# A change to a kernel

A Trainium2 kernel in raw Bass. Each change is traced through the code before it is run; then its result is given, and at the end why.

## The inputs

From the reference program:

~~~python
D_MODEL = 1024
BATCH = 1
SEQ = 256
DEPTH = 2
N_MIXERS = 2
N_RWKV_LAYERS = (DEPTH + 1) // 2
N_SB_LAYERS = DEPTH // 2
HEAD_DIM = 64
N_HEADS = D_MODEL // HEAD_DIM
D_DECAY_LORA = 64
D_AAA_LORA = 64
D_GATE_LORA = 128
N_TOKEN_SHIFT_MIX = 6
LNX_EPS = 64e-5
Q_BLOCK = 128
N_EXPERTS = 64
TOP_K = 8
D_EXPERT = D_MODEL // 4
D_SHARED = D_MODEL // 4
ROUTED_SCALE = 2.5
EXPERT_BLOCK = 128
RMS_EPS = 1e-6
N_ADA = 6
kernel_name = 'hybrid_rwkv7_stickbreak_moe_block'
_drawn_inputs = setup_inputs
def setup_inputs(seed: int = 0) -> dict:
    key = jax.random.key(seed)
    ks = iter(jax.random.split(key, 48))
    nrm = lambda shape, s: jax.random.normal(next(ks), shape, jnp.float32) * s
    D, NR, NS, L = D_MODEL, N_RWKV_LAYERS, N_SB_LAYERS, DEPTH
    E, F, FS = N_EXPERTS, D_EXPERT, D_SHARED
    inv = lambda n: float(n) ** -0.5
    return {
        'x': nrm((BATCH, SEQ, D), 1.0),
        'c': nrm((BATCH, D), 1.0),
        'ada_w': nrm((L, D, N_ADA * D), 0.5 * inv(D)),
        'ada_b': nrm((L, N_ADA * D), 0.02),
        'norm_pre_mix': 1.0 + nrm((L, D), 0.05),
        'norm_post_mix': 1.0 + nrm((L, D), 0.05),
        'norm_pre_ffn': 1.0 + nrm((L, D), 0.05),
        'norm_post_ffn': 1.0 + nrm((L, D), 0.05),
        'rwkv_mu': jax.random.uniform(next(ks), (NR, N_TOKEN_SHIFT_MIX, D), jnp.float32),
        'rwkv_w_rkv': nrm((NR, 3, D, D), inv(D)),
        'rwkv_w_w1': nrm((NR, D, D_DECAY_LORA), inv(D)),
        'rwkv_w_w2': nrm((NR, D_DECAY_LORA, D), 0.5 * inv(D_DECAY_LORA)),
        'rwkv_w0': jax.random.uniform(next(ks), (NR, D), jnp.float32, -6.0, -1.0),
        'rwkv_w_a1': nrm((NR, D, D_AAA_LORA), inv(D)),
        'rwkv_w_a2': nrm((NR, D_AAA_LORA, D), 0.5 * inv(D_AAA_LORA)),
        'rwkv_a0': nrm((NR, D), 0.1),
        'rwkv_w_g1': nrm((NR, D, D_GATE_LORA), inv(D)),
        'rwkv_w_g2': nrm((NR, D_GATE_LORA, D), inv(D_GATE_LORA)),
        'rwkv_k_k': 0.85 + nrm((NR, D), 0.05),
        'rwkv_k_a': 1.0 + nrm((NR, D), 0.05),
        'rwkv_r_k': nrm((NR, N_HEADS, HEAD_DIM), 0.1),
        'rwkv_lnx_g': 1.0 + nrm((NR, D), 0.05),
        'rwkv_lnx_b': nrm((NR, D), 0.01),
        'rwkv_w_o': nrm((NR, D, D), inv(D)),
        'sb_w_qkv': nrm((NS, D, 3 * D), inv(D)),
        'sb_w_o': nrm((NS, D, D), inv(D)),
        'moe_w_router': nrm((L, D, E), inv(D)),
        'moe_router_bias': nrm((L, E), 0.01),
        'moe_w_gate': nrm((L, E, D, F), inv(D)),
        'moe_w_up': nrm((L, E, D, F), inv(D)),
        'moe_w_down': nrm((L, E, F, D), inv(F)),
        'moe_ws_gate': nrm((L, D, FS), inv(D)),
        'moe_ws_up': nrm((L, D, FS), inv(D)),
        'moe_ws_down': nrm((L, FS, D), inv(FS)),
    }
def setup_inputs(seed=0):
    import zlib
    import numpy as np
    out = dict(_drawn_inputs(seed))
    spreads = {}
    factors = {'rwkv_lnx_b': 2.943}
    for name, (base, spread) in spreads.items():
        noise = np.random.default_rng([zlib.crc32(name.encode()), seed]).standard_normal(out[name].shape)
        drawn = base * np.exp(spread * noise) if base else spread * noise
        out[name] = __import__('jax').numpy.asarray(drawn.astype(out[name].dtype))
    for name, factor in factors.items():
        out[name] = (out[name] * factor).astype(out[name].dtype)
    return out
~~~

## The kernel

This version passes the check below. Parts that the changes do not touch are left out, as marked.

~~~python
from contextlib import ExitStack
import math
import concourse.bass as bass
from concourse import mybir
F32 = mybir.dt.float32
BF16 = mybir.dt.bfloat16
I32 = mybir.dt.int32
F32R = mybir.dt.float32r
ALU = mybir.AluOpType
ACT = mybir.ActivationFunctionType
AX = mybir.AxisListType
P = 128
STOP = 4
def hybrid_trunk(nc, a, out):
    _, S, D = a["x"].shape
    TT = S // P
    KC = D // P
    HD = a["rwkv_r_k"].shape[2]
    H = D // HD
    FC = D // P
# ... lines 21 to 24 left out
    NB = 512
    HB = D // NB
# ... lines 27 to 41 left out
    NADA = a["ada_w"].shape[2] // NB
    assert TT == 2 and KC == 8 and HD == 64 and F == 256 and NADA == 12
    with ExitStack() as ctx:
        def sb(name, shape):
            return ctx.enter_context(nc.sbuf_tensor(name, shape, F32))
        def sem(name):
            return ctx.enter_context(nc.semaphore(name))
        PS = ctx.enter_context(nc.psum_tensor("PS", [P, 8, NB], F32))
        x = sb("x", [P, TT, D])
        mt = sb("mt", [P, 5, D])
# ... lines 52 to 56 left out
        fromj = sb("fromj", [P, P])
        ones = sb("ones", [P, P])
        halves = sb("halves", [P, 2])
        sel = sb("sel", [P, 2 * NADA])
# ... lines 61 to 67 stand in the diff
        rstd = sb("rstd", [P, 8, TT])
        eps = sb("eps", [P, 1])
        hs = sb("hs", [P, 4, TT * H])
        bonus = sb("bonus", [P, TT * H])
        edec = sb("edec", [P, FC])
# ... lines 73 to 84 left out
        def at(kib, *dims):
            n = 1
            for d in dims:
                n *= d
            v = arena[:, int(kib * 256):int(kib * 256) + n]
            names = "abcd"[:len(dims)]
            if len(dims) == 1:
                return v
            return v.rearrange(f"p ({' '.join(names)}) -> p {' '.join(names)}", **dict(zip(names, dims)))
# ... lines 94 to 102 left out
        ART = at(48, FC, TT, 2, P)
        bT, kT = at(64, FC, S), at(72, FC, S)
        eX, eY = at(80, TT, D), at(88, TT, D)
        sq_kk, prod_k = at(64, TT, D), at(112, TT, D)
        home = {0: at(0, KC, NB), 1: at(24, KC, NB), 2: at(48, KC, NB), 3: at(96, KC, NB), 4: at(80, KC, NB)}
# ... lines 108 to 112 left out
        U = at(42, 2, NB)
        S0T = at(46, FC, HD)
        acc = at(152, 2, NB)
# ... lines 116 to 118 left out
        SK = [v.rearrange("p (f q c) -> p f q c", f=2, q=2) for v in (mt[:, 2, :], mt[:, 1, :], at(96, D), at(100, D), at(64, D), at(68, D), hT_flat[:, 0:D], hT_flat[:, D:2 * D])]
# ... lines 120 to 122 left out
        qkT = at(120, 2 * FC, S)
        zsb = [at(136, 4, 384), at(142, 4, 384), at(40, 4, 384), at(108, 4, 384)]
        spb = [at(148, 4, 384), mt[:, 0:2, :].rearrange("p a b -> p (a b)")[:, 0:1536].rearrange("p (a b) -> p a b", a=4), at(64, 4, 384), at(96, 4, 384)]
# ... lines 126 to 135 left out
        cols0 = mt[:, 1, 0:3 * KC].rearrange("p (n k) -> p n k", n=3)
# ... lines 137 to 157 left out
        zmask = mt[:, 1, NB:NB + 384]
# ... lines 159 to 163 left out
        mod_dram = nc.dram_tensor("mod_rows", [2 * NADA, NB], F32, kind="Internal").ap()
        ring_in = [sem(f"ring_in{i}") for i in range(5)]
        ring2_in = [sem(f"ring2_in{i}") for i in range(4)]
        down_in = [[sem(f"down_in{l}_{i}") for i in range(4)] for l in range(2)]
        moe_sems = [{n: sem(f"{n}{l}") for n in ("pick_ok", "gather_mm", "xg_act", "xg_dve", "pickT_mm", "pickT_ok", "gslot_ok", "gateup_mm", "sg_ok", "hidp_ok",
                                                 "hidpT_mm", "hidT2_ok", "y_mm", "yhi_ok", "ylo_ok")} for l in range(2)]
        hb_ok = sem("hb_ok"); hhi_ok = sem("hhi_ok"); hmid_ok = sem("hmid_ok"); hr_ok = sem("hr_ok"); mask_ok = sem("mask_ok"); pos_mm = sem("pos_mm"); flag_ok = sem("flag_ok"); below_ok = sem("below_ok"); rank_mm = sem("rank_mm"); idx_mm = sem("idx_mm"); hit_ok = sem("hit_ok")
        list_mm = sem("list_mm"); list_ok = sem("list_ok")
        x_in = sem("x_in"); router_in = sem("router_in"); ccol_in = sem("ccol_in"); adab_in = sem("adab_in"); small_in = sem("small_in"); lora_in = sem("lora_in"); rows_in = sem("rows_in")
        mpost_in = sem("mpost_in"); lnx_in = sem("lnx_in")
        const_ok = sem("const_ok"); pool_step = sem("pool_step"); crep_ok = sem("crep_ok");
        ada_mm = sem("ada_mm"); ada_part = sem("ada_part"); ada_row_mm = sem("ada_row_mm"); ada_row = sem("ada_row"); sum_ok = sem("sum_ok")
        mod_stored = [sem("mod_stored0"), sem("mod_stored1")]
        y_ok = sem("y_ok"); sqy_ok = sem("sqy_ok"); gy_ok = sem("gy_ok"); ssy_ok = sem("ssy_ok"); x_tile = sem("x_tile"); ssx_ok = sem("ssx_ok"); root_ok = sem("root_ok"); xp_act = sem("xp_act"); xp_dve = sem("xp_dve")
        cols_in = [sem(f"cols_in{s}") for s in range(1, STOP)]; cols0_ok = sem("cols0_ok")
        h_ready = sem("h_ready"); h_half = sem("h_half")
        tr_mm = sem("tr_mm"); tr_act = sem("tr_act"); tr_dve = sem("tr_dve")
        xs_ready = sem("xs_ready"); lora1_mm = sem("lora1_mm"); lora1_ok = sem("lora1_ok")
        lora2_mm = sem("lora2_mm"); lora2_ok = sem("lora2_ok")
        proj_mm = sem("proj_mm"); out_mm = sem("out_mm"); proj_ok = sem("proj_ok")
        cum_mm = sem("cum_mm"); decay_ok = sem("decay_ok"); var_ready = sem("var_ready"); std_ok = sem("std_ok")
# ... lines 185 to 191 stand in the diff
        gu_mm = sem("gu_mm"); silu_ok = sem("silu_ok"); hid_ok = sem("hid_ok"); hidT_mm = sem("hidT_mm"); hidT_ok = sem("hidT_ok"); down_mm = sem("down_mm")
        dve_step = sem("dve_step"); act_step = sem("act_step"); x_out = sem("x_out")
        def stored(i):
            return 16 * ((i - 4) // 2 + 1)
        x_d = a["x"].rearrange("b (t p) d -> p (b t) d", p=P)
        out_d = out.rearrange("b (t p) d -> p (b t) d", p=P)
        def tile_of(w, block):
            return w.rearrange("(p k) n -> p k n", k=KC)[:, :, block * NB:(block + 1) * NB]
        def row_on_all(v, n):
            return v.rearrange("(o n) -> o n", o=1).broadcast_to([P, n])
        ring, arrivals = [], [0] * 5
# ... lines 203 to 211 left out
                    (base[:, 2 * half:], down.rearrange("(p c) d -> p (c d)", c=FK))]
        ada_at, proj_at = {}, {}
        def ada_block(i, s, *free):
            ada_at[i] = ring_item(s, [(home[s], tile_of(a["ada_w"][i // NADA], i % NADA))], list(free))
# ... lines 216 to 223 stand in the diff
            ada_block(i, i)
        ada3_at = [ring_item(s, [(by_parity(home[3])[:, :, j, :], by_parity(tile_of(a["ada_w"][0], 3))[:, :, j, :])], []) for j, s in enumerate((3, 4))]
        low_rank_at = len(ring)
        rkv_block(0, 0, (ada_mm, 1))
        ada_block(4, 2, (ada_mm, 3))
        rkv_block(1, 1, (ada_mm, 2))
        ada_block(5, 3, (ada_mm, 4))
        rows_at = len(ring)
        ada_block(6, 4, (lora2_mm, 6))
        rkv_block(2, 2, (sum_ok, 1))
        ada_block(7, 0, (proj_mm, 1))
        ada_block(8, 4, (sum_ok, 3))
        rkv_block(3, 1, (proj_mm, 2))
        rkv_block(4, 0, (sum_ok, 4))
        ada_block(9, 2, (proj_mm, 3))
        rkv_block(5, 1, (proj_mm, 4))
# ... lines 240 to 249 stand in the diff
            return TOPS + SMALL + n, TOPS + 2 * n, TOPS + 2 * n + 1, n
        UNITS = TT
        base_in = {0: list(arrivals)}
# ... lines 253 to 255 left out
        for j, s in enumerate(qslots):
            free = [] if j < 4 else [(proj_mm, 6 + j - 4 + 1)]
            proj_at[8 + j] = ring_item(s, [(slot(s, KC, NB), tile_of(a["sb_w_qkv"][0], j))], free)
        for j, s in enumerate((1, 2)):
            proj_at[14 + j] = ring_item(s, [(slot(s, KC, NB), tile_of(a["sb_w_o"][0], j))], [(proj_mm, 6 + 2 + j + 1)])
# ... lines 261 to 263 left out
        def _(sp):
# ... lines 265 to 270 left out
            def moe(layer):
# ... lines 272 to 294 left out
                def load_listed(e, n, gateup_free, down_free):
                    sp.wait_ge(gateup_mm, gateup_free)
                    for m in range(len(e)):
                        expert_at_register(e[m], (first + 1 + n + m) % 4, slice(0, 2), arrive)
                    sp.wait_ge(y_mm, down_free)
                    for m in range(len(e)):
                        expert_at_register(e[m], (first + 1 + n + m) % 4, slice(2, 3), arrive_down)
# ... lines 302 to 352 left out
        def _(pool):
# ... lines 354 to 365 left out
            g.affine_select(out=sel[:], in_=sel[:], compare_op=ALU.not_equal, fill=1.0, base=-BIAS0, pattern=[[-1, 2 * NADA]], channel_multiplier=1).then_inc(const_ok, 1)
            link(g.memset(ones[:], 1.0))
# ... lines 368 to 379 left out
            g.affine_select(out=fromj[:], in_=ones[:], compare_op=ALU.is_ge, fill=0.0, base=0, pattern=[[-1, P]], channel_multiplier=1).then_inc(const_ok, 1)
            pool.dma_start(mu[:], a["rwkv_mu"][0].rearrange("n (p k) -> p n k", k=KC)).then_inc(small_in, 16)
            pool.dma_start(cols0[:, 2, :], a["norm_pre_mix"][0].rearrange("(p k) -> p k", k=KC)).then_inc(small_in, 16)
            def load_post(s):
                l, off = s // 2, NADA // 2 * (s % 2) + NADA * (s // 2)
                gain = "norm_post_mix" if s % 2 == 0 else "norm_post_ffn"
                pool.wait_ge(mod_stored[1], stored(off + 5))
                pool.wait_ge(mod_stored[0], stored(off + 4))
                flat = mod_dram.rearrange("a b -> (a b)")
                pool.dma_start(mt[:, 3, :], row_on_all(flat[(off + 4) * NB:(off + 6) * NB], D)).then_inc(mpost_in, 16)
                pool.dma_start(mt[:, 4, :], row_on_all(a[gain][l], D)).then_inc(mpost_in, 16)
            pool.wait_ge(xs_ready, KC)
            pool.dma_start(mt[:, 0, :], row_on_all(a["rwkv_lnx_g"][0], D)).then_inc(lnx_in, 16)
            pool.wait_ge(ada_row_mm, 4)
            g.memset(apart[0:BIAS0], 0.0).then_inc(apart_zero, 1)
# ... lines 395 to 400 left out
            for fc in range(FC):
                pool.wait_ge(arb_copy, fc + 1)
                part = ARB4[:, :, 2 * fc:2 * fc + 2, :]
                g.affine_select(out=part, in_=part, compare_op=ALU.is_ge, fill=0.0, base=0, pattern=[[0, TT], [0, 2], [1, P]], channel_multiplier=-1).then_inc(arb_ok, 1)
            for n in range(FC):
# ... lines 406 to 413 stand in the diff
            flat = mod_dram.rearrange("a b -> (a b)")
            for s in range(1, STOP):
                off = NADA // 2 * (s % 2) + NADA * (s // 2)
                gain = "norm_pre_mix" if s % 2 == 0 else "norm_pre_ffn"
                for n in range(2):
                    pool.dma_start(cols[:, s - 1, n, :], flat[(off + 2 * n) * NB:(off + 2 * n + 2) * NB].rearrange("(p k) -> p k", k=KC)).then_inc(cols_in[s - 1], 16)
# ... lines 420 to 428 left out
        def _(pe):
            mm = nc.tensor.matmul
            first_bank = (7, 0)
            def first_products(i):
                for sl, v in ((ada_at[i],) if i < 3 else (ada3_at[0],)):
                    pe.wait_ge(ring_in[sl], v)
                if i >= 2:
                    pe.wait_ge(ada_part, i - 1)
                w = home[i]
# ... lines 438 to 442 left out
                last.then_inc(ada_mm, 1)
            def first_rows(i):
                pe.wait_ge(ada_part, i + 1)
                half = slice(64 * (i % 2), 64 * (i % 2) + 64)
                part = (apart, apart2)[i % 2]
                for k in range(KC):
                    c = KC * (i // 2) + k
                    last = mm(PS[half, 6, c:c + 1], part[0:APN, k:NB:KC], sel[0:APN, i:i + 1], start=(c == 0), stop=True, skip_group_check=True)
                last.then_inc(ada_row_mm, 1)
            def ada(i):
                s, v = ada_at[i]
                if i not in VEC_ADA:
                    pe.wait_ge(ring_in[s], v)
                if i >= 6:
# ... lines 457 to 465 stand in the diff
                for q in range(4):
                    last = mm(PS[32 * q:32 * q + 1, bank, 0:P], sel[0:APN, i:i + 1], apart[0:APN, q * P:(q + 1) * P], start=False, stop=True, skip_group_check=True)
                last.then_inc(ada_mm, 1)
# ... lines 469 to 497 left out
            def proj_tile(n, t, bank):
                s, v = proj_at[n]
                pe.wait_ge(ring2_in[s], v)
                for k in range(KC):
                    last = mm(PS[:, bank, :], hTsrc(k, t), slot(s, KC, NB)[:, k, :], start=(k == 0), stop=(k == KC - 1))
                return last
            def proj(n, src, banks, free):
# ... lines 505 to 508 left out
                w = slot(s, KC, NB)
# ... lines 510 to 575 left out
            for fc in range(FC):
# ... lines 577 to 579 left out
            ada(4)
            ada(5)
            proj(1, xs_of(3), (2, 3), [])
            ada(6)
            ada(7)
            pe.wait_ge(decay_ok, 1)
            pe.wait_ge(ada_row, 4)
# ... lines 587 to 590 left out
            ada(8)
            pe.wait_ge(ada_row, 5)
# ... lines 593 to 595 left out
            ada(9)
# ... lines 597 to 601 left out
            for fc in range(FC):
                if fc >= 3:
                    pe.wait_ge(sb_ok, fc - 2)
                for t in range(TT):
                    for p in range(2):
                        last = mm(PS[:, 2 * (fc % 3) + p, t * 256:(t + 1) * 256], bT[64 * p:64 * p + 64, fc, t * P:(t + 1) * P],
                                  ART[64 * p:64 * p + 64, fc, t, :, :], start=(t == 0), stop=(t == 1), skip_group_check=True)
                last.then_inc(sb_mm, 1)
            FP = FC // 2
            def score_k(t, j):
                n, b = FP * t + j, 2 * (j % 2)
                if n < 2:
                    pe.wait_ge(sb_ok, FC - 1 + n)
                else:
                    pe.wait_ge(sk_copy, n - 1)
                for f in range(2):
                    fc = 2 * j + f
                    for p in range(2):
                        last = mm(PS[:, b + p, f * 256:(f + 1) * 256], kT[64 * p:64 * p + 64, fc, t * P:(t + 1) * P],
                                  ART[64 * p:64 * p + 64, fc, t, :, :], start=(f == 0), stop=True, skip_group_check=True)
                last.then_inc(sk_mm, 1)
            def score_v(t, j):
                n = FP * t + j
                pe.wait_ge(sk_ok, n + 1)
                for f in range(2):
                    fc = 2 * j + f
                    for p in range(2):
                        rhs = v_[:, t, head(fc, p) * HD:(head(fc, p) + 1) * HD]
                        mm(PS[:, p, fc * HD:(fc + 1) * HD], SK[n][:, f, p, 0:P], rhs, start=(fc == 0), stop=False, skip_group_check=True)
                        last = mm(PS[:, 4 + p, fc * HD:(fc + 1) * HD], SK[n][:, f, p, P:2 * P], rhs, start=(fc == 0), stop=False, skip_group_check=True)
                last.then_inc(xo_mm, 1)
            for j in range(FP):
                score_k(0, j)
            pe.wait_ge(xs_ready, KC * 6)
            proj(4, hTsrc, (4, 5), [])
            proj(5, hTsrc, (6, 7), [(ada_row, 6)])
# ... lines 638 to 643 stand in the diff
                else:
                    pe.wait_ge(o_ok, 1)
# ... lines 646 to 657 stand in the diff
                    pe.wait_ge(sk_copy, FC)
                    pe.wait_ge(tb_ok, 1)
                for i in range(4):
# ... lines 661 to 686 stand in the diff
                last.then_inc(o_mm, 1)
                if t == 0:
                    for fc in range(FC):
                        for p in range(2):
                            cols = slice(head(fc, p) * HD, (head(fc, p) + 1) * HD)
                            mm(PS[64 * p:64 * p + 64, 2, fc * HD:(fc + 1) * HD], a_[:, 0, cols], U[:, p, fc * HD:(fc + 1) * HD], start=(fc == 0), stop=False, skip_group_check=True)
                            last = mm(PS[64 * p:64 * p + 64, 2, fc * HD:(fc + 1) * HD], k_[:, 0, cols], v_[:, 0, cols], start=False, stop=True, skip_group_check=True)
                    last.then_inc(st_mm, 1)
                for m in SOLVE_ADA[t][5]:
                    ada(m)
            def out_tile(n, t_set, t, j):
                sl, v = proj_at[n + j]
                pe.wait_ge((ring_in if n < 8 else ring2_in)[sl], v)
                turned_tile(t_set, t)
                for k in range(KC):
                    last = mm(PS[:, 2 * t + j, :], hTsrc(k, t), slot(sl, KC, NB)[:, k, :], start=(k == 0), stop=(k == KC - 1))
# ... lines 703 to 706 left out
            pe.wait_ge(o_ok, 2)
# ... lines 708 to 714 left out
            def moe(layer, t_set):
# ... lines 716 to 749 left out
                mm(PS[:, 7, 2 * E:3 * E], ones[:], mask[:, 0, :], start=False, stop=True, skip_group_check=True)
# ... lines 751 to 786 left out
                def ranks():
                    pe.wait_ge(below_ok, layer + 1)
                    mm(PS[:, 6, 0:E], ones[0:E, :], below, start=True, stop=True, skip_group_check=True)
                    mm(PS[0:E, 6, E:E + 1], below, ones[0:E, 0:1], start=False, stop=True, skip_group_check=True).then_inc(rank_mm, 1)
                def window_numbers():
                    pe.wait_ge(flag_ok, layer + 1)
                    mm(PS[0:E, 6, 2 * E:2 * E + NW], upto[0:E, 0, 0:E], efl[:, 0, :], start=False, stop=False, skip_group_check=True)
                    mm(PS[0:E, 6, 2 * E:2 * E + NW], ones[0:E, 0:E], efl[:, 1, :], start=False, stop=True, skip_group_check=True).then_inc(idx_mm, 1)
                def list_rows():
# ... lines 796 to 800 left out
                    mm(PS[0:1, 7, RANKED + 2 * LIST:RANKED + 2 * LIST + NW], ones[0:E, 0:1], efl[:, 0, :], start=False, stop=True, skip_group_check=True).then_inc(list_mm, 1)
# ... lines 802 to 813 left out
                def step(g, q, parts=PAIR, follow=PAIR, final=False):
# ... lines 815 to 881 left out
            if STOP >= 3:
# ... lines 883 to 905 left out
                def v_half(b, t):
# ... lines 907 to 911 left out
                    for k in range(KC):
                        last = mm(PS[:, 6 + t, :], hTsrc(k, t), slot(s, KC, NB)[:, k, :], start=(k == 0), stop=(k == KC - 1))
                    last.then_inc(v_mm, 1)
                def tail_sums(g, half):
# ... lines 916 to 918 left out
                    for j in (2 * half, 2 * half + 1):
                        mm(PS[:, 4 + j % 2, 0:384], fromj[:], spb[g][:, j, :], start=True, stop=False, skip_group_check=True)
                        last = mm(PS[:, 4 + j % 2, P:S], ones[:], spb[g][:, j, S:384], start=False, stop=True, skip_group_check=True)
                    last.then_inc(rc_mm, 1)
                def weigh_v(g):
# ... lines 924 to 927 left out
                    for j in range(4):
                        hd = 4 * g + j
                        w, c = spb[g][:, j, :], j * P
                        v0, v1 = (qkv[:, t, 2 * D + hd * HD:2 * D + (hd + 1) * HD] for t in range(TT))
                        mm(PS[:, g, c:c + HD], w[:, 0:P], v0, start=(j == 0), stop=True, skip_group_check=True)
                        mm(PS[:, g, c + HD:c + P], w[:, P:2 * P], v0, start=False, stop=False, skip_group_check=True)
                        last = mm(PS[:, g, c + HD:c + P], w[:, 2 * P:384], v1, start=False, stop=True, skip_group_check=True)
# ... lines 935 to 964 left out
        def _(act):
# ... lines 966 to 971 left out
            def copy(out_, in_):
                return fn(out_, in_, ACT.Copy)
            def first_ada(i):
                act.wait_ge(ada_mm, i + 1)
                if i >= 2:
                    act.wait_ge(ada_row_mm, i - 1)
# ... lines 978 to 988 stand in the diff
                act.wait_ge(sqy_ok, 2 * s + (TT - t if at_once else t + 1))
                fn(ms[:, 2 * s + 1, t:t + 1], ss[:, 2 * s + 1, t:t + 1], ACT.Sqrt, scale=1.0 / D, bias=eps[:]).then_inc(ssy_ok, 1)
            def square_x(s, t):
# ... lines 992 to 994 left out
            def scale_x(s, t):
                act.wait_ge(root_ok, 2 * s + t + 1)
                fn(h[:, t, 0:NB].rearrange("p (k q) -> p k q", k=KC // 2), by_chunk(x[:, t, :])[:, 0:KC // 2], ACT.Copy, scale=rstd[:, 2 * s, t:t + 1]).then_inc(xp_act, 1)
# ... lines 998 to 1002 left out
            def turn(n, dst, tiles=(0, 1)):
                for t in tiles:
                    act.wait_ge(tr_mm, 4 * n + 2 * t + 1)
                    copy(dst(t, 0), PS[:, 4, :].rearrange("p (k s) -> p k s", k=4)).then_inc(tr_act, 1)
# ... lines 1007 to 1010 left out
            def post_pre(s, t_set):
                for t in range(TT):
# ... lines 1013 to 1018 left out
                    copy(hpart[0][:, t, :], h[:, t, :]).then_inc(hhi_ok, 1)
# ... lines 1020 to 1030 left out
            for part in (apart, apart2):
                act.dma_start(part[BIAS0:APN], a["ada_b"].rearrange("l (n c) -> (l n) c", c=NB)).then_inc(adab_in, 16)
# ... lines 1033 to 1035 left out
            fn(crep[:], ccol[:].rearrange("p (k o) -> p k o", o=1).broadcast_to([P, KC, 32]), ACT.Copy).then_inc(crep_ok, 1)
# ... lines 1037 to 1059 left out
            def take_rkv(n, bank):
                act.wait_ge(proj_mm, n + 1)
                copy((k_, r_, v_)[n // 2][:, :, n % 2 * NB:(n % 2 + 1) * NB], PS[:, bank:bank + 2, :]).then_inc(proj_ok, 1)
# ... lines 1063 to 1071 left out
            fn(edec[:], PS[:, 5, 0:FC], ACT.Exp, scale=-DECAY).then_inc(decay_ok, 1)
            ada(4)
            ada(5)
            take_rkv(0, 0)
            take_rkv(1, 2)
            ada(6)
            ada(7)
            act.wait_ge(cum_mm, 2)
            act.wait_ge(sum_ok, 5)
# ... lines 1081 to 1085 left out
            ada(8)
# ... lines 1087 to 1089 left out
            ada(9)
            for n, dst in ((1, lambda t, b: bT[:, 4 * b:4 * b + 4, t * P:(t + 1) * P]),
                           (2, lambda t, b: kT[:, 4 * b:4 * b + 4, t * P:(t + 1) * P]),
                           (3, lambda t, b: ART[:, 4 * b:4 * b + 4, t, 0, :]),
                           (4, lambda t, b: ART[:, 4 * b:4 * b + 4, t, 1, :])):
                turn(n, dst)
            for fc in range(FC):
                act.wait_ge(sb_mm, fc + 1)
                b = 2 * (fc % 3)
                copy(ARB4[:, :, 2 * fc:2 * fc + 2, :], PS[:, b:b + 2, :].rearrange("p q (t m c) -> p t m q c", t=TT, m=2)[:, :, 1]).then_inc(arb_copy, 1)
            def take_k(t, j):
                n, b = FC // 2 * t + j, 2 * (j % 2)
                act.wait_ge(sk_mm, n + 1)
                if n == 2:
                    act.wait_ge(bonus_ok, 1)
                copy(SK[n], PS[:, b:b + 2, :].rearrange("p q (f c) -> p f q c", f=2)).then_inc(sk_copy, 1)
            for j in range(FC // 2):
                take_k(0, j)
            take_rkv(4, 4)
# ... lines 1109 to 1116 stand in the diff
            for t in range(TT):
# ... lines 1118 to 1137 stand in the diff
            turn(5, hdst, tiles=(1,))
            post_pre(0, 6)
            def moe(layer, s, t_set):
                act.wait_ge(hr_ok, TT * (layer + 1))
                copy(hpart[1], hrest).then_inc(hmid_ok, 1)
# ... lines 1143 to 1147 left out
                for t in range(TT):
                    act.wait_ge(hidT_mm, UNITS * layer + t + 1)
                    copy(actT[:, t], PS[:, 6 - 2 * t, 0:F].rearrange("p (c s) -> p c s", c=FK)).then_inc(hidT_ok, 1)
# ... lines 1151 to 1156 left out
                def y_parts(i):
                    act.wait_ge(Q["y_mm"], i * 2 + 2)
                    copy(ypart[:, 0, :].rearrange("p (b c) -> p b c", b=HB), PS[:, 6:8, :]).then_inc(Q["yhi_ok"], 1)
                def last_y_parts(i):
                    for b in range(HB):
                        act.wait_ge(Q["y_mm"], i * 2 + (1 + b))
                        copy(ypart[:, 0, b * NB:(b + 1) * NB], PS[:, 6 + b, :]).then_inc(Q["yhi_ok"], 1)
                def pair(i, par, final=False):
                    first_pair = isinstance(i, int) and i == 0
                    act.wait_ge(Q["pickT_mm"], i + 1)
                    copy(pickT[:, par], PS[:, 5, 0:TT * P].rearrange("p (t s) -> p t s", t=TT)).then_inc(Q["pickT_ok"], 1)
# ... lines 1168 to 1174 left out
                    copy(hidT, PS[:, 5, F:2 * F].rearrange("p (c s) -> p c s", c=FK)).then_inc(Q["hidT2_ok"], 1)
# ... lines 1176 to 1190 left out
            if STOP >= 3:
                post_pre_at_once(1, 7)
                def take_proj(n, bank):
                    act.wait_ge(proj_mm, 6 + n + 1)
                    fn(qkv[:, :, n * NB:(n + 1) * NB], PS[:, bank:bank + 2, :], ACT.Copy, scale=HD ** -0.5 if n < 2 else 1.0).then_inc(proj_ok, 1)
                for n in range(4):
                    take_proj(n, 2 * (n % 2))
                for n in (8, 9):
                    turn(n, (lambda o: lambda t, b: qkT[:, o + 4 * b:o + 4 * b + 4, t * P:(t + 1) * P])((n - 8) * FC))
# ... lines 1200 to 1208 left out
                def take_v(b, t):
                    act.wait_ge(v_mm, 2 * b + t + 1)
                    copy(qkv[:, t, 2 * D + b * NB:2 * D + (b + 1) * NB], PS[:, 6 + t, :]).then_inc(v_ok, 1)
# ... lines 1212 to 1230 left out
        def _(dve):
# ... lines 1232 to 1255 left out
            def gain_y(s, t, at_once=False):
                dve.wait_ge(*((y_ok, 2 * s + 1) if at_once and t == 0 else (sqy_ok, 2 * s + (1 if at_once else t + 1))))
                V.tensor_tensor(yG[:, t, :].rearrange("p (b c) -> p b c", b=HB), PS[:, 2 * t:2 * t + 2, :], mt[:, 3, :].rearrange("p (b c) -> p b c", b=HB), ALU.mult).then_inc(gy_ok, 1)
# ... lines 1259 to 1263 left out
            def scale_x(s, t):
# ... lines 1265 to 1267 left out
                V.tensor_scalar(h[:, t, NB:2 * NB].rearrange("p (k q) -> p k q", k=KC // 2), x[:, t, :].rearrange("p (q k) -> p k q", k=KC)[:, KC // 2:],
# ... lines 1269 to 1318 left out
            def heads(v):
                return v.rearrange("p t (h d) -> p (t h) d", d=HD)
            def both(row):
                return row.rearrange("p (o d) -> p o d", o=1).broadcast_to([P, TT, D])
            def per_head(col):
                return col.rearrange("p (n o) -> p n o", o=1).broadcast_to([P, TT * H, HD])
            dve.wait_ge(rows_in, 48)
            dve.wait_ge(lora2_ok, 4)
            V.scalar_tensor_tensor(out=prod_k, in0=a_, scalar=-1.0, in1=both(karow), op0=ALU.add, op1=ALU.mult)
# ... lines 1328 to 1336 stand in the diff
                k = KC - 1
                V.scalar_tensor_tensor(out=acc_, in0=w[:, k, :], scalar=ccol[:, k:k + 1], in1=acc_, op0=ALU.mult, op1=ALU.add).then_inc(sum_ok, 1)
            for i in range(4, 9):
                ada_sums(i)
# ... lines 1341 to 1358 left out
            ada_sums(9)
# ... lines 1360 to 1363 left out
            turn(3, lambda t, b: ART[:, 4 * b:4 * b + 4, t, 0, :])
            turn(4, lambda t, b: ART[:, 4 * b:4 * b + 4, t, 1, :])
            dve.wait_ge(prodr_ok, 1)
            V.tensor_reduce(bonus[:], heads(prod_k), AX.X, ALU.add).then_inc(bonus_ok, 1)
            for fc in range(FC):
                dve.wait_ge(arb_copy, fc + 1)
                b = 2 * (fc % 3)
                V.tensor_tensor(AAB4[:, :, 2 * fc:2 * fc + 2, :], PS[:, b:b + 2, :].rearrange("p q (t m c) -> p t m q c", t=TT, m=2)[:, :, 0],
                                upto[:, 0, :].rearrange("p (o a c) -> p o a c", o=1, a=1).broadcast_to([P, TT, 2, P]), ALU.mult).then_inc(sb_ok, 1)
            def head_norm(t, step):
                o_t, v_t, sq = o_[:, t:t + 1, :], v_[:, t:t + 1, :], (mt[:, 2:3, :], lnsq[:, 0:1, :])[t]
                mean, var, std = (hs[:, i, t * H:(t + 1) * H] for i in (0, 2, 3))
                col = lambda v: v.rearrange("p (n o) -> p n o", o=1).broadcast_to([P, H, HD])
                row = lambda i: mt[:, i:i + 1, :]
                if step == 0:
                    link(V.tensor_reduce(mean, heads(o_t), AX.X, ALU.add))
                    link(V.tensor_scalar(mean, mean, -1.0 / HD, None, ALU.mult))
                elif step == 1:
                    link(V.tensor_tensor(heads(o_t), heads(o_t), col(mean), ALU.add))
                elif step == 2:
                    link(V.tensor_tensor(sq, o_t, o_t, ALU.mult))
                elif step == 3:
                    link(V.tensor_reduce(var, heads(sq), AX.X, ALU.add))
                    link(V.tensor_scalar(var, var, 1.0 / HD, LNX_EPS, ALU.mult, ALU.add))
                elif step == 4:
                    V.reciprocal(var, var).then_inc(var_ready, 1)
                    if t == 0:
                        link(V.tensor_tensor(heads(v_t), heads(v_t), col(bonus[:, 0:H]), ALU.mult))
                elif step == 5:
                    link(V.tensor_tensor(heads(v_[:, 1:2, :]), heads(v_[:, 1:2, :]), col(bonus[:, H:2 * H]), ALU.mult))
                elif step == 6:
                    if t == 0:
                        dve.wait_ge(lnx_in, 32)
                        link(V.tensor_tensor(v_, v_, both(mt[:, 1, :]), ALU.add))
                elif step == 7:
                    dve.wait_ge(std_ok, t + 2)
                    link(V.tensor_tensor(heads(o_t), heads(o_t), col(std), ALU.mult))
                elif step == 8:
                    link(V.tensor_tensor(o_t, o_t, row(0), ALU.mult))
                    link(V.tensor_tensor(o_t, o_t, v_t, ALU.add))
                else:
                    V.tensor_tensor(hperm(t), o_[:, t, :].rearrange("p (q k) -> p q k", k=KC), g_[:, t, :].rearrange("p (q k) -> p q k", k=KC),
                                    ALU.mult).then_inc(h_half, 1)
            dve.wait_ge(sb_ok, FC)
            dve.wait_ge(tr_mm, 20)
            for i in range(4):
                blk = slice(32 * i, 32 * i + 32)
                last = V.transpose(DT[blk].rearrange("p s t -> p t s"), AAB[blk, :, blk].rearrange("p u t -> p t u"))
            link(last)
            for t in range(TT):
                if t == 0:
                    dve.wait_ge(ti_init, 1)
                    for s in range(31):
                        w = 31 - s
                        prod = at(22, 1 + s, w)
                        link(V.tensor_tensor(prod, TTi[:, 0:s + 1, s:s + 1].broadcast_to([P, s + 1, w]), DT[:, s:s + 1, s + 1:32].broadcast_to([P, s + 1, w]), ALU.mult))
# ... lines 1420 to 1442 stand in the diff
            for step in (0, 1):
                head_norm(1, step)
            turn_tile(5, 0, hdst)
            for step in (2, 3, 4, 6, 7, 8, 9):
                head_norm(1, step)
            turn_tile(5, 1, hdst)
            post_pre(0, 6)
            def moe(layer, s, t_set):
# ... lines 1451 to 1455 left out
                link(V.tensor_tensor(biased, sc, rb.broadcast_to([P, TT, E]), ALU.add))
# ... lines 1457 to 1631 left out
            if STOP >= 3:
# ... lines 1633 to 1639 left out
                def take_z(g):
                    dve.wait_ge(z_mm, g + 1)
                    V.tensor_tensor(zsb[g], PS[:, 0:4, 0:384], zmask.rearrange("p (o c) -> p o c", o=1).broadcast_to([P, 4, 384]), ALU.add).then_inc(z_ok, 1)
# ... lines 1643 to 1700 left out
~~~

## The check

Each version is built for the chip and then run in the instruction-level simulator with its race detector on. The run must end, and the outputs must be finite and agree with the reference within bounds. A version can fail by a data race, a semaphore race, a deadlock, NaN or inf, wrong values, a read of memory that it has not written, or a refusal by the build. The simulator fills memory that was never written with NaN and refuses most reads of bytes that still belong to an earlier tile. The race detector takes semaphore waits and drains, with what follows from them, as order. Queue order serves between TensorE's matmuls and transposes, except in the row-tile case below; on another engine it does not order a compute instruction's write after an earlier compute instruction's read, whatever the distance. It also counts as data races, when nothing orders them, two engines on one PSUM bank and 32-partition quadrant, reads included; two matmuls from different row tiles of one tiling mode into one bank and quadrant; and two Pool instructions in which different Q7 cores both read or both write the same 16 partitions, the cores being counted from each operand's start partition. A wait on an engine's compute instruction covers its earlier compute instructions. Most reads of SBUF or PSUM bytes last written under another tensor's name are refused, padding included.

## Change 1, to the kernel above

~~~diff
--- before.py
+++ after.py
@@ -61,7 +61,7 @@
         ccol = sb("ccol", [P, KC])
         crep = sb("crep", [P, KC, 32])
         BIAS0, APN = 97, 97 + 2 * NADA
-        apart, apart2, arow = mt[:, 4, NB:2 * NB], mt[:, 4, 0:NB], mt[0:BIAS0, 3, 0:2 * P].rearrange("p (b c) -> p b c", b=2)
+        apart, apart2, arow = mt[:, 4, NB:2 * NB], mt[:, 4, 0:NB], mt[0:BIAS0, 3, 0:4 * P].rearrange("p (b c) -> p b c", b=4)
         mu = sb("mu", [P, 6, KC])
         ss = sb("ss", [P, 8, TT])
         ms = sb("ms", [P, 8, TT])
@@ -185,7 +185,7 @@
         prodk_ok = sem("prodk_ok"); prodr_ok = sem("prodr_ok"); bonus_ok = sem("bonus_ok"); apart_zero = sem("apart_zero"); arb_copy = sem("arb_copy"); arb_ok = sem("arb_ok"); sk_copy = sem("sk_copy"); tok_ready = sem("tok_ready")
         sb_mm = sem("sb_mm"); sb_ok = sem("sb_ok"); sk_mm = sem("sk_mm"); sk_ok = sem("sk_ok"); xo_mm = sem("xo_mm")
         ti_init = sem("ti_init"); tb_ok = sem("tb_ok")
-        xacc_mm = sem("xacc_mm"); acc_act = sem("acc_act"); acc_dve = sem("acc_dve"); ub_mm = sem("ub_mm"); u_act = sem("u_act"); u_dve = sem("u_dve")
+        xacc_mm = sem("xacc_mm"); acc_ok = sem("acc_ok"); ub_mm = sem("ub_mm"); u_ok = sem("u_ok")
         o_mm = sem("o_mm"); o_ok = sem("o_ok"); st_mm = sem("st_mm"); s0_ok = sem("s0_ok")
         ccol_ok = sem("ccol_ok"); v_mm = sem("v_mm"); v_ok = sem("v_ok"); z_mm = sem("z_mm"); z_ok = sem("z_ok"); l_ok = sem("l_ok"); sp_ok = sem("sp_ok"); rc_mm = sem("rc_mm"); ez_ok = sem("ez_ok"); w_ok = sem("w_ok"); pv_mm = sem("pv_mm")
         log_mm = sem("log_mm"); sc_ok = sem("sc_ok")
@@ -216,8 +216,13 @@
         def rkv_block(n, s, *free):
             m = (1, 0, 2)[n // HB]
             proj_at[n] = ring_item(s, [(home[s], tile_of(a["rwkv_w_rkv"][0, m], n % HB))], [*free])
-        VEC_ADA = range(4, 10)
-        ada_sum = [mt[:, 1 + i // 2, i % 2 * NB:(i % 2 + 1) * NB] for i in range(4)]
+        VEC_ADA = [4, 5, 6, 7, 8, 9, 11, 13, 15, 17, 19, 21]
+        def ada_sum(i):
+            if i < 10:
+                return mt[:, 1 + i % 4 // 2, i % 2 * NB:(i % 2 + 1) * NB]
+            return at(72 + 2 * (i // 2 % 4), NB)
+        def summed(i):
+            return VEC_ADA.index(i) + 1
         def by_parity(w):
             return w.rearrange("p (q j) n -> p q j n", j=2)
         for i in range(3):
@@ -240,10 +245,10 @@
         ada_block(10, 0, (proj_mm, 5))
         ada_block(11, 1, (proj_mm, 6))
         for i in range(12, 2 * NADA):
-            ada_block(i, i % 2, (ada_mm, i - 1))
+            ada_block(i, i % 2, (sum_ok, summed(i - 2)) if i - 2 in VEC_ADA else (ada_mm, i - 1))
         for j in range(HB):
             proj_at[6 + j] = ring_item(j, [(home[j], tile_of(a["rwkv_w_o"][0], j))], [(ada_mm, 23 + j)])
-        SOLVE_ADA = [[[10], [11], [12], [13, 14], [15], [16]], [[17], [18], [19, 20], [21], [22], [23]]]
+        SOLVE_ADA = [[[11, 12], [], [13, 14], [], [15], [16]], [[18], [], [19, 20], [21], [22], [23]]]
         PAIR = [[(0, 0, W), (1, W, 2 * W)], [(2, 0, W), (3, W, 2 * W)]]
         MIX = [[(0, 0, W), (1, W, W + WQ), (2, W + WQ, 2 * W)], [(3, 0, W), (3, W, 2 * W)]]
         def mixed(n):
@@ -406,8 +411,14 @@
                 pool.wait_ge(sk_copy, n + 1)
                 part = SK[n].rearrange("p f q (m c) -> p (f q) m c", m=2)
                 g.affine_select(out=part, in_=part, compare_op=ALU.is_ge, fill=0.0, base=-1, pattern=[[0, 4], [1, 2], [1, P]], channel_multiplier=-1).then_inc(sk_ok, 1)
+            def store_row(i):
+                pool.wait_ge(ada_row, i - 4 + 1)
+                pool.dma_start(mod_dram[i].rearrange("(q c) -> q c", q=4), arow[0:BIAS0:32, i % 4, :]).then_inc(mod_stored[i % 2], 16)
+            store_row(10)
             pool.wait_ge(xo_mm, FC // 2)
             pool.dma_start(mt[:, 1, :], row_on_all(a["rwkv_lnx_b"][0], D)).then_inc(lnx_in, 16)
+            for i in range(11, 2 * NADA):
+                store_row(i)
             pool.wait_ge(mod_stored[1], stored(2 * NADA - 1))
             pool.wait_ge(mod_stored[0], stored(2 * NADA - 2))
             load_post(0)
@@ -457,9 +468,9 @@
                     pe.wait_ge(ada_row, i - 5)
                 w, bank = home[s], 6 + i % 2
                 if i in VEC_ADA:
-                    pe.wait_ge(sum_ok, i - 3)
+                    pe.wait_ge(sum_ok, summed(i))
                     for q in range(4):
-                        mm(PS[32 * q:32 * q + 32, bank, 0:P], ones[:, 0:32], ada_sum[i % 4][:, q * P:(q + 1) * P], start=True, stop=False, skip_group_check=True)
+                        mm(PS[32 * q:32 * q + 32, bank, 0:P], ones[:, 0:32], ada_sum(i)[:, q * P:(q + 1) * P], start=True, stop=False, skip_group_check=True)
                 for k in range(0 if i in VEC_ADA else KC):
                     for q in range(4):
                         mm(PS[32 * q:32 * q + 32, bank, 0:P], crep[:, k, :], w[:, k, q * P:(q + 1) * P], start=(k == 0), stop=False, skip_group_check=True)
@@ -638,6 +649,7 @@
             for j in range(FP):
                 score_k(1, j)
             pe.wait_ge(proj_ok, 6)
+            ada(10)
             for t in range(TT):
                 if t == 0:
                     pe.wait_ge(sk_copy, FC - 1)
@@ -646,12 +658,15 @@
                 for j in range(FP):
                     score_v(t, j)
                 if t:
+                    ada(17)
                     pe.wait_ge(s0_ok, 1)
+                    for p in range(2):
+                        for fc in range(FC):
+                            last = mm(PS[:, p, fc * HD:(fc + 1) * HD], ART[64 * p:64 * p + 64, fc, t, 0, :], S0T[64 * p:64 * p + 64, fc, :], start=False, stop=False, skip_group_check=True)
+                        last.then_inc(xacc_mm, 1)
                     for fc in range(FC):
                         for p in range(2):
                             mm(PS[:, 4 + p, fc * HD:(fc + 1) * HD], ART[64 * p:64 * p + 64, fc, t, 1, :], S0T[64 * p:64 * p + 64, fc, :], start=False, stop=False, skip_group_check=True)
-                            last = mm(PS[:, p, fc * HD:(fc + 1) * HD], ART[64 * p:64 * p + 64, fc, t, 0, :], S0T[64 * p:64 * p + 64, fc, :], start=False, stop=False, skip_group_check=True)
-                    last.then_inc(xacc_mm, 1)
                 for i in SOLVE_ADA[t][0]:
                     ada(i)
                 if t == 0:
@@ -661,26 +676,23 @@
                     n = 4 * t + i
                     rows = slice(32 * i, 32 * i + 32)
                     if i:
-                        pe.wait_ge(u_act, n)
-                        pe.wait_ge(u_dve, n)
-                        for fc in range(FC):
-                            for p in range(2):
+                        for p in range(2):
+                            pe.wait_ge(u_ok, 2 * (n - 1) + p + 1)
+                            for fc in range(FC):
                                 last = mm(PS[rows, p, fc * HD:(fc + 1) * HD], AAB[0:32 * i, t * H + head(fc, p), rows], U[0:32 * i, p, fc * HD:(fc + 1) * HD],
                                           start=False, stop=False, skip_group_check=True)
-                        last.then_inc(xacc_mm, 1)
-                    pe.wait_ge(acc_act, n + 1)
-                    pe.wait_ge(acc_dve, n + 1)
-                    for fc in range(FC):
-                        for p in range(2):
+                            last.then_inc(xacc_mm, 1)
+                    for p in range(2):
+                        pe.wait_ge(acc_ok, 2 * n + p + 1)
+                        for fc in range(FC):
                             last = mm(PS[rows, 2 + p, fc * HD:(fc + 1) * HD], TB[rows, t * H + head(fc, p), :], acc[rows, p, fc * HD:(fc + 1) * HD],
                                       start=(fc == 0), stop=True, skip_group_check=True)
-                    last.then_inc(ub_mm, 1)
+                        last.then_inc(ub_mm, 1)
                     for m in SOLVE_ADA[t][1 + i]:
                         ada(m)
                 if t == 0:
                     pe.wait_ge(arb_ok, FC)
-                pe.wait_ge(u_act, 4 * t + 4)
-                pe.wait_ge(u_dve, 4 * t + 4)
+                pe.wait_ge(u_ok, 8 * (t + 1))
                 for fc in range(FC):
                     for p in range(2):
                         last = mm(PS[:, 4 + p, fc * HD:(fc + 1) * HD], ARB[:, t * H + head(fc, p), :], U[:, p, fc * HD:(fc + 1) * HD], start=False, stop=True, skip_group_check=True)
@@ -978,11 +990,12 @@
                 copy((apart, apart2)[i % 2][0:BIAS0], PS[0:BIAS0, (7, 0)[i % 2], :]).then_inc(ada_part, 1)
             def ada(i):
                 act.wait_ge(ada_mm, i + 1)
-                if i >= 6:
-                    act.wait_ge(mod_stored[i % 2], stored(i - 2))
-                copy(arow[:, i % 2, :], PS[0:BIAS0, 6 + i % 2, 0:P]).then_inc(ada_row, 1)
-                act.wait_ge(ada_row, i - 4 + 1)
-                act.dma_start(mod_dram[i].rearrange("(q c) -> q c", q=4), arow[0:BIAS0:32, i % 2, :]).then_inc(mod_stored[i % 2], 16)
+                if i >= 8:
+                    act.wait_ge(mod_stored[i % 2], stored(i - 4))
+                copy(arow[:, i % 4, :], PS[0:BIAS0, 6 + i % 2, 0:P]).then_inc(ada_row, 1)
+                if i < 10:
+                    act.wait_ge(ada_row, i - 4 + 1)
+                    act.dma_start(mod_dram[i].rearrange("(q c) -> q c", q=4), arow[0:BIAS0:32, i % 4, :]).then_inc(mod_stored[i % 2], 16)
             def square_y(s, t, at_once=False):
                 act.wait_ge(y_ok, 2 * s + t + 1)
                 fn(h[:, t, :], PS[:, 2 * t:2 * t + 2, :], ACT.Square, accum_out=ss[:, 2 * s + 1, t:t + 1]).then_inc(sqy_ok, 1)
@@ -1109,8 +1122,7 @@
             take_rkv(5, 6)
             for j in range(FC // 2):
                 take_k(1, j)
-            for i in SOLVE_ADA[0][0]:
-                ada(i)
+            ada(10)
             def head_std(t):
                 act.wait_ge(var_ready, t + 2)
                 fn(hs[:, 3, t * H:(t + 1) * H], hs[:, 2, t * H:(t + 1) * H], ACT.Sqrt).then_inc(std_ok, 1)
@@ -1118,20 +1130,25 @@
                 for i in range(4):
                     n = 4 * t + i
                     rows = slice(32 * i, 32 * i + 32)
+                    for p in range(2):
+                        if i == 0:
+                            act.wait_ge(xo_mm, FC // 2 * (t + 1))
+                        if n >= 1:
+                            act.wait_ge(xacc_mm, 2 * (n - 1) + p + 1)
+                        copy(acc[rows, p, :], PS[rows, p, :]).then_inc(acc_ok, 1)
                     if i == 0:
-                        act.wait_ge(xo_mm, FC // 2 * (t + 1))
-                    if n >= 1:
-                        act.wait_ge(xacc_mm, n)
-                    copy(acc[rows, 0, :], PS[rows, 0, :]).then_inc(acc_act, 1)
-                    act.wait_ge(ub_mm, n + 1)
-                    copy(U[rows, 0, :], PS[rows, 2, :]).then_inc(u_act, 1)
+                        for m in SOLVE_ADA[t][0]:
+                            ada(m)
+                    for p in range(2):
+                        act.wait_ge(ub_mm, 2 * n + p + 1)
+                        copy(U[rows, p, :], PS[rows, 2 + p, :]).then_inc(u_ok, 1)
                     for m in SOLVE_ADA[t][1 + i]:
                         ada(m)
-                    if t == 1 and i == 2:
+                    if t == 1 and i == 3:
                         head_std(0)
                 act.wait_ge(o_mm, t + 1)
                 copy(o_[:, t, :].rearrange("p (f q d) -> p q f d", f=FC, q=2), PS[:, 4:6, :].rearrange("p q (f d) -> p q f d", f=FC)).then_inc(o_ok, 1)
-                for m in SOLVE_ADA[t][5] + (SOLVE_ADA[1][0] if t == 0 else []):
+                for m in SOLVE_ADA[t][5] + ([17] if t == 0 else []):
                     ada(m)
             turn(5, hdst, tiles=(0,))
             head_std(1)
@@ -1328,9 +1345,11 @@
             def ada_sums(i):
                 sl, v = ada_at[i]
                 dve.wait_ge(ring_in[sl], v)
-                if i >= 8:
+                if i in (8, 9):
                     dve.wait_ge(ada_mm, i - 3)
-                acc_, w = ada_sum[i % 4], home[sl]
+                if i >= 19:
+                    dve.wait_ge(ada_mm, i - 7)
+                acc_, w = ada_sum(i), home[sl]
                 link(V.tensor_scalar(acc_, w[:, 0, :], ccol[:, 0:1], None, ALU.mult))
                 for k in range(1, KC - 1):
                     link(V.scalar_tensor_tensor(out=acc_, in0=w[:, k, :], scalar=ccol[:, k:k + 1], in1=acc_, op0=ALU.mult, op1=ALU.add))
@@ -1420,23 +1439,19 @@
                         last = V.tensor_tensor(TTi[:, 0:s + 1, s + 1:32], TTi[:, 0:s + 1, s + 1:32], prod, ALU.add)
                         link(last)
                     V.transpose(TB.rearrange("p u t -> p t u"), TTi.rearrange("p s t -> p t s")).then_inc(tb_ok, 1)
-                for i in range(4):
-                    n = 4 * t + i
-                    rows = slice(32 * i, 32 * i + 32)
-                    if i == 0:
-                        dve.wait_ge(xo_mm, FC // 2 * (t + 1))
-                    if n >= 1:
-                        dve.wait_ge(xacc_mm, n)
-                    V.tensor_copy(acc[rows, 1, :], PS[rows, 1, :]).then_inc(acc_dve, 1)
-                    if t:
-                        head_norm(0, 2 * i)
-                    dve.wait_ge(ub_mm, n + 1)
-                    V.tensor_copy(U[rows, 1, :], PS[rows, 3, :]).then_inc(u_dve, 1)
-                    if t and i < 3:
-                        head_norm(0, 2 * i + 1)
-                if t == 0:
-                    dve.wait_ge(st_mm, 1)
-                    V.tensor_tensor(S0T, PS[:, 2, :].rearrange("p (f d) -> p f d", f=FC), edec[:].rearrange("p (f o) -> p f o", o=1).broadcast_to([P, FC, HD]), ALU.mult).then_inc(s0_ok, 1)
+            dve.wait_ge(sk_mm, FC)
+            for i in (11, 13, 15, 17):
+                ada_sums(i)
+            dve.wait_ge(st_mm, 1)
+            V.tensor_tensor(S0T, PS[:, 2, :].rearrange("p (f d) -> p f d", f=FC), edec[:].rearrange("p (f o) -> p f o", o=1).broadcast_to([P, FC, HD]), ALU.mult).then_inc(s0_ok, 1)
+            dve.wait_ge(o_ok, 1)
+            for step in range(4):
+                head_norm(0, step)
+            ada_sums(19)
+            dve.wait_ge(xo_mm, FC)
+            for step in (4, 5, 6):
+                head_norm(0, step)
+            ada_sums(21)
             for step in (7, 8, 9):
                 head_norm(0, step)
             dve.wait_ge(o_ok, 2)
~~~

### Trace

1. Hunks in order.
- `arow` grows from 2 to 4 slots in `mt[0:97, 3, 0:512]`.
- `acc_act/acc_dve` and `u_act/u_dve` become `acc_ok` and `u_ok`.
- `VEC_ADA` gains 11, 13, 15, 17, 19, 21; their sums go to `at(72 + 2*(i//2%4), NB)`.
- Ring frees for blocks 12 to 23 may use `sum_ok`; `SOLVE_ADA` is regrouped.
- Pool stores mod rows 10 to 23; ACT keeps rows 4 to 9.
- PE: `ada` waits `summed(i)`; `ada(10)` and `ada(17)` move; solve loops split by `p`, one increment per `p`.
- ACT: `ada` waits `stored(i - 4)` from i = 8; ACT takes all `acc`/`U` copies.
- DVE: solve copies go; sums 11 to 21 and `head_norm(0)` are laid out in line.

2. Do the solve counts agree? `xacc_mm` gets 2 for each of n = 1, 2, 3 (total 6), 2 from the S0 products (8), and 2 for each of n = 5, 6, 7 (14). ACT waits `2*(n-1)+p+1`: 1, 2 at n = 1; 7, 8 at n = 4; 13, 14 at n = 7. `acc_ok` and `ub_mm` reach 2n+p+1 on both sides, and PE's `u_ok` wait of `8 * (t + 1)` is 8 then 16. All match.

3. Does the split by `p` put PE and ACT in one bank and quadrant? When ACT reads bank 0 rows i, PE is on bank 1 or on one of banks 4 to 7, or on bank 2 after `acc_ok`. When ACT reads bank 2, PE is on bank 3 or, in `ada`, on bank 6 or 7, or behind `u_ok` on banks 0/1 at other rows or on banks 4/5. PE rewrites bank 2 for `st_mm` only after `u_ok` 8, and the t = 1 products into bank 2 follow `pe.wait_ge(s0_ok, 1)`, which covers the DVE read. U at n = 4 is overwritten after `ub_mm` 9, later on PE than the t = 0 reads of U. No collision remains here.

4. New sum slots: 11→74, 13→76, 15→78, 17→72, 19→74, 21→76 KiB, 2 KiB each. They lie in `kT` (72 to 80), whose readers are the `score_k` products; `dve.wait_ge(sk_mm, FC)` is 8, all of them. Reuse at 19 waits `ada_mm` 12, so row 11 is done; at 21 it waits 14, so row 13 is done. Printed views SK (64 to 72) and `home[4]` (80 to 96) stay clear. Some arena names are in omitted lines; nothing is claimed of them.

5. Do ring frees and sums close a cycle? Block 13 waits `sum_ok` 7 (sum 11), block 14 `ada_mm` 13 (PE `ada(12)`), block 16 `ada_mm` 15 (PE `ada(14)`, between t = 0 solve steps). DVE sum 17 needs block 17, behind block 16. PE reaches `ada(14)` with only ACT and `tb_ok`, which DVE gives before sum 11. Sum 21 needs block 20, behind `ada_mm` 19; PE `ada(18)` needs only `s0_ok`, given after sum 17. Progress is possible throughout. `w_o` tiles still free on `ada_mm` 23 and 24.

6. `head_norm(0)` lost its neighbours. Steps 0 to 3 follow `o_ok` 1; steps 4 to 6, which change `v_`, follow `dve.wait_ge(xo_mm, FC)`, the last read of `v_` by `score_v`, while the `st_mm` wait covers the tile 0 read. `head_std(0)` at t = 1, i = 3 waits for `var_ready`, which DVE gives without needing that ACT step. Ordered.

7. Now `arow` and `mod_stored`. There are four slots but still two semaphores, `mod_stored[i % 2]`. Before, `ada(i)` waited `stored(i - 2)` prior to its copy, and each row's store follows its copy, so one parity had at most one store in flight. Now the wait is `stored(i - 4)` and starts at i = 8. Can two stores of one parity be in flight while a wait asks for only the first?

8. Run it for parity 0. Row 4: store, +16. Row 6: `if i >= 8` is false, no wait, store, +16. Row 8: `wait_ge(mod_stored[0], stored(4))` = 16*(0+1) = 16. Stores 4 and 6 are both issued and neither is awaited in any printed line of ACT between. They write different DRAM rows and read slots 0 and 2, so no data dependence holds the second. The value 16 can be met by increments of row 6, or by a mixture, while row 4 is still read from slot 0, which row 8 then overwrites. Parity 1 is the same: rows 5 and 7, with row 9 waiting for 16.

9. Does the shared ACT queue put the two completions in order? The Trainium skill's page "DMA: Bandwidth & Descriptors" says completion is not FIFO per issuing engine, and that two DMAs in flight sharing one semaphore can pass a wait before the first has landed; it asks for one semaphore per in-flight slot. So queue order does not close it.

10. A later trip crosses queues. Row 10: ACT waits `stored(6)` = 32, copies, then Pool's `store_row(10)` waits only `ada_row` 7 and issues on Pool's queue. Row 8's store from ACT may still be in flight. Row 12 waits `stored(8)` = 48, which increments of row 10 can fill. Later, Pool stores 10 and 12 overlap, and row 14 waits 64. The last trip, row 23, waits `stored(19)` = 128 with store 21 possibly outstanding. The totals `stored(23)` and `stored(22)` before `load_post(0)` are unambiguous.

11. Is the Pool store itself ordered after the copy? `pool.wait_ge(ada_row, i - 4 + 1)` covers row i, since ACT makes the rows in ascending order 10, 11, 12, ..., 23. Rows 0, 32, 64, 96 are inside the 97 copied. That part is sound.

12. Weighing: the solve handshakes, ring and sum slots balance. The fault met first is row 8's wait for 16 on `mod_stored[0]` with stores 4 and 6 both able to satisfy it. It is structural rather than a matter of timing, as nothing orders those increments against the wait. The overwrite of `arow` slot 0 under store 4 follows from the same hole and could be reported as a data race instead, but the ambiguous wait comes before that copy. A semaphore race is the forecast.

Verdict before the run: it fails with a semaphore race (chance of passing: 8 in 100).

### Result

The version failed with a semaphore race.

~~~text
SemaphoreRace: Activation (I-5633) waits for semaphore $177 mod_stored0 >= 16, which can be met by Activation (I-5606) (incremented it to 16) and also by Activation (I-5618) (incremented it to 32): on hardware the wait may pass after either.
~~~

## Trying a fix

Step 8 found it: row 8's wait for 16 on `mod_stored0` (I-5633) can be met by row 4's store, likely I-5606, or row 6's, likely I-5618. Each of `arow`'s four slots gets its own semaphore and count; steps 9 and 10's later rows share the slip.

~~~diff
--- before.py
+++ after.py
@@ -174,5 +174,5 @@
         const_ok = sem("const_ok"); pool_step = sem("pool_step"); crep_ok = sem("crep_ok");
         ada_mm = sem("ada_mm"); ada_part = sem("ada_part"); ada_row_mm = sem("ada_row_mm"); ada_row = sem("ada_row"); sum_ok = sem("sum_ok")
-        mod_stored = [sem("mod_stored0"), sem("mod_stored1")]
+        mod_stored = [sem(f"mod_stored{i}") for i in range(4)]
         y_ok = sem("y_ok"); sqy_ok = sem("sqy_ok"); gy_ok = sem("gy_ok"); ssy_ok = sem("ssy_ok"); x_tile = sem("x_tile"); ssx_ok = sem("ssx_ok"); root_ok = sem("root_ok"); xp_act = sem("xp_act"); xp_dve = sem("xp_dve")
         cols_in = [sem(f"cols_in{s}") for s in range(1, STOP)]; cols0_ok = sem("cols0_ok")
@@ -193,5 +193,5 @@
         dve_step = sem("dve_step"); act_step = sem("act_step"); x_out = sem("x_out")
         def stored(i):
-            return 16 * ((i - 4) // 2 + 1)
+            return 16 * ((i - 4) // 4 + 1)
         x_d = a["x"].rearrange("b (t p) d -> p (b t) d", p=P)
         out_d = out.rearrange("b (t p) d -> p (b t) d", p=P)
@@ -389,6 +389,6 @@
                 l, off = s // 2, NADA // 2 * (s % 2) + NADA * (s // 2)
                 gain = "norm_post_mix" if s % 2 == 0 else "norm_post_ffn"
-                pool.wait_ge(mod_stored[1], stored(off + 5))
-                pool.wait_ge(mod_stored[0], stored(off + 4))
+                pool.wait_ge(mod_stored[(off + 5) % 4], stored(off + 5))
+                pool.wait_ge(mod_stored[(off + 4) % 4], stored(off + 4))
                 flat = mod_dram.rearrange("a b -> (a b)")
                 pool.dma_start(mt[:, 3, :], row_on_all(flat[(off + 4) * NB:(off + 6) * NB], D)).then_inc(mpost_in, 16)
@@ -414,5 +414,5 @@
             def store_row(i):
                 pool.wait_ge(ada_row, i - 4 + 1)
-                pool.dma_start(mod_dram[i].rearrange("(q c) -> q c", q=4), arow[0:BIAS0:32, i % 4, :]).then_inc(mod_stored[i % 2], 16)
+                pool.dma_start(mod_dram[i].rearrange("(q c) -> q c", q=4), arow[0:BIAS0:32, i % 4, :]).then_inc(mod_stored[i % 4], 16)
             store_row(10)
             pool.wait_ge(xo_mm, FC // 2)
@@ -420,6 +420,6 @@
             for i in range(11, 2 * NADA):
                 store_row(i)
-            pool.wait_ge(mod_stored[1], stored(2 * NADA - 1))
-            pool.wait_ge(mod_stored[0], stored(2 * NADA - 2))
+            for i in range(2 * NADA - 4, 2 * NADA):
+                pool.wait_ge(mod_stored[i % 4], stored(i))
             load_post(0)
             flat = mod_dram.rearrange("a b -> (a b)")
@@ -992,9 +992,9 @@
                 act.wait_ge(ada_mm, i + 1)
                 if i >= 8:
-                    act.wait_ge(mod_stored[i % 2], stored(i - 4))
+                    act.wait_ge(mod_stored[i % 4], stored(i - 4))
                 copy(arow[:, i % 4, :], PS[0:BIAS0, 6 + i % 2, 0:P]).then_inc(ada_row, 1)
                 if i < 10:
                     act.wait_ge(ada_row, i - 4 + 1)
-                    act.dma_start(mod_dram[i].rearrange("(q c) -> q c", q=4), arow[0:BIAS0:32, i % 4, :]).then_inc(mod_stored[i % 2], 16)
+                    act.dma_start(mod_dram[i].rearrange("(q c) -> q c", q=4), arow[0:BIAS0:32, i % 4, :]).then_inc(mod_stored[i % 4], 16)
             def square_y(s, t, at_once=False):
                 act.wait_ge(y_ok, 2 * s + t + 1)
~~~

Each slot's semaphore has one store in flight: row i waits for row i - 4's count before its copy, and its own store follows that copy. Rows 20 to 23 each end at 80, and Pool waits for all four. The two added semaphores only replace the two net ones that the change removed. The risks are a use of `mod_stored` in left-out lines and a race over the new sum slots or the wider `arow`, hidden so far. A pass is likelier than not. Chance of passing: 77 in 100.

The patched version stopped with an error in the simulator.

~~~text
RuntimeError: Attempt to update semaphore #179 mod_stored2 in software dma but it must start at 0 and instead its value is 16
~~~

### A second try, on top of the first

The first try's cause held and the race message is gone, but its patch left a second fault: software DMAs need a semaphore that starts at 0. ACT's store of row 6 brings `mod_stored2` to 16, then `store_row(10)` issues Pool's first DMA on it. Change 1 set this off by moving rows 10 to 23 to Pool on ACT's semaphores; the others mix likewise. A repair can give each queue its own. The message numbers and printed declarations suggest that index 255 is already used, so four must likely serve: two parities for ACT, two for Pool. Each queue then has to wait for row i - 2's count before it issues row i, so that a wait for row i - 4 cannot be met early.

~~~diff
--- before.py
+++ after.py
@@ -193,5 +193,7 @@
         dve_step = sem("dve_step"); act_step = sem("act_step"); x_out = sem("x_out")
         def stored(i):
-            return 16 * ((i - 4) // 4 + 1)
+            return 16 * ((i - (10 if i >= 10 else 4)) // 2 + 1)
+        def store_sem(i):
+            return mod_stored[i % 2 + (2 if i >= 10 else 0)]
         x_d = a["x"].rearrange("b (t p) d -> p (b t) d", p=P)
         out_d = out.rearrange("b (t p) d -> p (b t) d", p=P)
@@ -389,6 +391,6 @@
                 l, off = s // 2, NADA // 2 * (s % 2) + NADA * (s // 2)
                 gain = "norm_post_mix" if s % 2 == 0 else "norm_post_ffn"
-                pool.wait_ge(mod_stored[(off + 5) % 4], stored(off + 5))
-                pool.wait_ge(mod_stored[(off + 4) % 4], stored(off + 4))
+                pool.wait_ge(store_sem(off + 5), stored(off + 5))
+                pool.wait_ge(store_sem(off + 4), stored(off + 4))
                 flat = mod_dram.rearrange("a b -> (a b)")
                 pool.dma_start(mt[:, 3, :], row_on_all(flat[(off + 4) * NB:(off + 6) * NB], D)).then_inc(mpost_in, 16)
@@ -414,5 +416,7 @@
             def store_row(i):
                 pool.wait_ge(ada_row, i - 4 + 1)
-                pool.dma_start(mod_dram[i].rearrange("(q c) -> q c", q=4), arow[0:BIAS0:32, i % 4, :]).then_inc(mod_stored[i % 4], 16)
+                if i >= 12:
+                    pool.wait_ge(store_sem(i - 2), stored(i - 2))
+                pool.dma_start(mod_dram[i].rearrange("(q c) -> q c", q=4), arow[0:BIAS0:32, i % 4, :]).then_inc(store_sem(i), 16)
             store_row(10)
             pool.wait_ge(xo_mm, FC // 2)
@@ -420,6 +424,6 @@
             for i in range(11, 2 * NADA):
                 store_row(i)
-            for i in range(2 * NADA - 4, 2 * NADA):
-                pool.wait_ge(mod_stored[i % 4], stored(i))
+            for i in range(2 * NADA - 2, 2 * NADA):
+                pool.wait_ge(store_sem(i), stored(i))
             load_post(0)
             flat = mod_dram.rearrange("a b -> (a b)")
@@ -992,9 +996,11 @@
                 act.wait_ge(ada_mm, i + 1)
                 if i >= 8:
-                    act.wait_ge(mod_stored[i % 4], stored(i - 4))
+                    act.wait_ge(store_sem(i - 4), stored(i - 4))
                 copy(arow[:, i % 4, :], PS[0:BIAS0, 6 + i % 2, 0:P]).then_inc(ada_row, 1)
                 if i < 10:
                     act.wait_ge(ada_row, i - 4 + 1)
-                    act.dma_start(mod_dram[i].rearrange("(q c) -> q c", q=4), arow[0:BIAS0:32, i % 4, :]).then_inc(mod_stored[i % 4], 16)
+                    if i >= 6:
+                        act.wait_ge(store_sem(i - 2), stored(i - 2))
+                    act.dma_start(mod_dram[i].rearrange("(q c) -> q c", q=4), arow[0:BIAS0:32, i % 4, :]).then_inc(store_sem(i), 16)
             def square_y(s, t, at_once=False):
                 act.wait_ge(y_ok, 2 * s + t + 1)
~~~

ACT's pair ends at 48 each and Pool's at 112, and Pool's pair starts at 0. Row i's increments follow those of row i - 2, so an uncounted increment comes after the ones that a wait for row i - 4 counted. Each added wait is for a store that the same engine issued earlier, so it adds no cycle. What remains is a fault in left-out lines or a race in the new sum slots, which the earlier stops could still hide. Chance of passing: 80 in 100.

The patched version passed the check.

The pass confirms both repairs: one store in flight per semaphore, and a pair for each queue. It is a cure, not run on a chip. The limit on semaphores was not tested. "Row i's increments follow those of row i - 2" fails for rows 10 and 11: ACT waits only for rows 6 and 7 there. That is harmless across pairs. Stores of one parity and queue no longer overlap.

## Why change 1 failed

The first rule is the Trainium skill's, on its DMA page: two DMAs in flight on one semaphore can fill one count together. Before the change, `if i >= 6:` waited `stored(i - 2)` ahead of each copy and store, which held one store per parity in flight. On a chip the wait could pass early and row 8's copy overwrite `arow` slot 0 while row 4's store still reads it, putting wrong bytes in `mod_dram`.

The second rule is the simulator's: a semaphore must be 0 when a software DMA first updates it, here Pool's. The same page asks that a semaphore be 0 at its first DMA use. Before the change ACT issued all of rows 4 to 23, so no semaphore of the pair passed from one queue to the other. In change 1 Pool's row 10 would have met the semaphore of rows 4, 6 and 8, well above 0, but the race stopped the run first.

The trace in hindsight. The forecast was right, and steps 7 and 8 decided it: one parity, two unawaited stores, a wait for 16.

Step 10's numbers hold: `stored(8)` = 16*((8-4)//2+1) = 48, `stored(6)` = 32 and `stored(19)` = 128. It saw ACT's and Pool's stores share a semaphore, but weighed only the ambiguous counts. The requirement that a software DMA's semaphore start at 0 was missed, and the first try kept that fault. The patched version gives Pool's rows their own pair.

Step 5 is false in "PE reaches `ada(14)` with only ACT and `tb_ok`": `ada(11)` and `ada(13)` come before it on PE and wait for `sum_ok` 7 and 8, which are DVE's sums 11 and 13. DVE makes both before sum 17. The step is also false in "PE `ada(18)` needs only `s0_ok`": on PE the wait for `o_ok` 1 and `ada(17)`, which waits for `sum_ok` 10, come before it. DVE makes sum 17 before it gives `s0_ok`, and `o_ok` 1 is ACT's after the t = 0 products, so the step's conclusion that no cycle closes still stands.

Step 4 left other arena names open, as their lines are not printed. The patched version leaves the sum slots as they were and passed, which settles them for the simulator's check.

To carry over. When a buffer ring is deepened so that a wait moves from two uses back to four, check that no wait's count can be filled by a store that it does not count: such a store must be ordered after the wait, or after the stores that the wait counts. Keeping one store in flight per semaphore does this, and so does a semaphore for each in-flight slot. When some of the stores also move to Pool, give that queue semaphores of its own that still stand at 0.
